# A change to a kernel

A Trainium2 kernel in raw Bass. Each change is traced through the code before it is run; then its result is given, and at the end why.

## The inputs

From the reference program:

~~~python
D_MODEL = 1024
BATCH = 1
SEQ = 512
DEPTH = 2
ATT_HEADS = 8
ATT_KV_HEADS = 2
HEAD_DIM = 64
IDX_HEADS = 8
IDX_DIM = 64
TOPK_MAX = 256
Q_BLOCK = 128
ROPE_THETA = 10000.0
RWKV_HEADS = 4
RWKV_HEAD = 64
RWKV_DECAY_LORA = 32
RWKV_A_LORA = 32
RWKV_MV_LORA = 32
RWKV_GATE_LORA = 64
RWKV_GN_EPS = 64e-5
GDN_HEADS = 4
GDN_HEAD = 64
GDN_CONV = 4
GDN_CHUNK = 64
D_FF = 2816
NORM_EPS = 1e-6
ATT_W = ATT_HEADS * HEAD_DIM
KV_W = ATT_KV_HEADS * HEAD_DIM
RWKV_W = RWKV_HEADS * RWKV_HEAD
GDN_W = GDN_HEADS * GDN_HEAD
MIX_W = ATT_W + RWKV_W + GDN_W
ATT_SPLITS = (ATT_W, KV_W, KV_W, IDX_HEADS * IDX_DIM, IDX_DIM, IDX_HEADS)
RWKV_SPLITS = (RWKV_W, RWKV_W, RWKV_W, RWKV_DECAY_LORA, RWKV_A_LORA, RWKV_GATE_LORA)
GDN_SPLITS = (GDN_W, GDN_W, GDN_W, GDN_W, GDN_HEADS, GDN_HEADS)
RWKV_IN = sum(RWKV_SPLITS)
GROUP_SPLITS = (sum(ATT_SPLITS), RWKV_IN, sum(GDN_SPLITS))
IN_W = sum(GROUP_SPLITS)
GRID_W = 64
CTX_LEN = 256
N_EVEN = (DEPTH + 1) // 2
N_ODD = DEPTH // 2
def setup_inputs(seed=0):
    out = dict(first_inputs(seed))
    for name, value in second_inputs(seed + 1).items():
        if name != "x":
            out[name + "_2"] = value
    return out
def setup_inputs(seed=0):
    import zlib
    import numpy as np
    out = dict(_drawn_inputs(seed))
    spreads = {}
    factors = {'att_q_norm': 8.0,
     'att_k_norm': 8.0,
     'rwkv_a0': 3.08,
     'rwkv_gn_w': 5.625,
     'rwkv_gn_b': 5.206,
     'rwkv_v0': 8.0,
     'rwkv_v_down': 7.233,
     'rwkv_v_up': 7.099,
     'gdn_o_norm': 4.679,
     'ctx_2': 6.401,
     'ada_b_2': 2.751,
     'norm1_g_2': 2.783,
     'norm2_g_2': 4.311,
     'q_norm_g_2': 8.0,
     'kv_norm_g_2': 8.0,
     'q_gain_2': 8.0,
     'k_gain_2': 8.0}
    for name, (base, spread) in spreads.items():
        noise = np.random.default_rng([zlib.crc32(name.encode()), seed]).standard_normal(out[name].shape)
        drawn = base * np.exp(spread * noise) if base else spread * noise
        out[name] = __import__('jax').numpy.asarray(drawn.astype(out[name].dtype))
    for name, factor in factors.items():
        out[name] = (out[name] * factor).astype(out[name].dtype)
    return out
~~~

## The kernel

This version passes the check below. Parts that the changes do not touch are left out, as marked.

~~~python
from contextlib import ExitStack
import numpy as np
import concourse.bass as bass
from concourse import mybir
P = 128
T = 512
D = 1024
KD = D // P
FF = 2816
NF = FF // P
DEPTH = 2
TB = T // P
CTX = 256
TK = T + CTX
HD = 64
QKD = 96
NORM_EPS = 1e-6
RING = 4
FFN_ORDER = (7, 4, 5, 6, 0, 1, 2, 3)
TILE = 1024
# ... lines 21 to 26 left out
ATT_TILES = 12
# ... lines 28 to 34 left out
BASE = {}
N_TILES = 0
for _name, _n in PHASES:
    BASE[_name] = N_TILES
# ... lines 39 to 41 left out
ADA_PER_FFN = ADA_TILES // 4
# ... lines 43 to 57 left out
CONSTS = [("ident", P), ("ones", P), ("ones_head", P), ("rot", P), ("cos", T), ("sin", T), ("strict", P), ("incl", P),
          ("causal_neg", P), ("decay_neg", P), ("sel_pair", 2 * P), ("sel_head", 4 * P), ("eps", 4), ("levels", N_LEVELS * P)]
CONSTS_2 = [("rot2", P), ("cos2", T), ("sin2", T)]
CONST_AT = {}
# ... lines 62 to 70 left out
EPS_NORM, EPS_L2, EPS_GN, EPS_ONE = range(4)
GN_EPS = 64e-5
# ... lines 73 to 78 left out
def build_program(nc, io, out):
# ... lines 80 to 82 left out
    with ExitStack() as ctx:
        def sb(name, shape, dt=F32):
            return ctx.enter_context(nc.sbuf_tensor(name, shape, dt))
        S = {}
        def sem(*names):
            for name in names:
                S[name] = ctx.enter_context(nc.semaphore(name))
# ... lines 90 to 93 left out
        w_hi = sb("w_hi", [P, RING, TILE], F32R)
        sil = sb("sil", [P, 2, T])
        sq = sb("sq", [P, 2, T])
        squares = (sq[:, 0, :], sq[:, 1, :], sil[:, 0, :], sil[:, 1, :])
        rtok = sb("rtok", [P, TB])
# ... lines 99 to 107 left out
        with nc.sbuf_tensor("w_raw", [P, RING, TILE], F32) as w_raw:
            pass
        w_lo = sb("w_lo", [P, RING, TILE], F32R)
        with nc.sbuf_tensor("core_mem", [P, 16, T], F32) as core_mem:
            pass
        h_hi = sb("h_hi", [P, KD, T], F32R)
        h_lo = sb("h_lo", [P, KD, T], F32R)
        with ExitStack() as ffn_scope:
            a_hi = ffn_scope.enter_context(nc.sbuf_tensor("a_hi", [P, NF, T], F32R))
            a_lo = ffn_scope.enter_context(nc.sbuf_tensor("a_lo", [P, NF, T], F32R))
            ada_raw = ffn_scope.enter_context(nc.sbuf_tensor("ada_raw", [P, 2, TILE], F32))
        with ExitStack() as mla_scope:
            def rounded(name, shape):
                return mla_scope.enter_context(nc.sbuf_tensor(name, shape, F32R))
# ... lines 122 to 128 left out
        mem = sb("mem", [P, 48, T])
        ps = ctx.enter_context(nc.psum_tensor("ps", [P, 8, T], F32))
        def const(name, lo=0, n=P):
            return consts[:, CONST_AT[name] + lo:CONST_AT[name] + lo + n]
        def param(name, c=0, n=1):
            return params[:, PARAM_AT[name] + c:PARAM_AT[name] + c + n]
# ... lines 135 to 139 left out
        def eps(which):
            return const("eps", which, 1)
# ... lines 142 to 145 left out
        U_KI, U_QI, U_K, U_Q, U_V, U_MISC = 0, 2, 6, 7, 1, 11
        U_Z, U_Y = 27, 29
        def att_unit(m):
            return {1: U_MISC, 11: U_V}.get(m, m)
# ... lines 150 to 172 left out
        HALF = T // 2
# ... lines 174 to 190 left out
        INDEX_PAIRS = [(n, c) for n in (3, 2, 1) for c in range(4)]
        FIRST_INDEX_TILE = 6
        def index_pair(tile):
# ... lines 194 to 199 stand in the diff
            return core_mem[:, S_P + i, :] if i < 2 else sq[:, i - 2, :]
        N_PAIRS = len(ITEMS) // 2
# ... lines 202 to 233 left out
        x_loaded = [ctx.enter_context(nc.semaphore(f"x_loaded{s}")) for s in range(2)]
        w_loaded = [ctx.enter_context(nc.semaphore(f"w_loaded{s}")) for s in range(RING)]
# ... lines 236 to 241 stand in the diff
        sem("proj_out", "rot_ready", "roped", "head_sq", "head_sum", "head_std", "head_inv", "head_spread", "head_done")
        sem("wi_ready", "v_ready", "v_out", "index_ready", "relu_ready", "score_added", "bonus_taken")
        sem("s_ready", "max_ready", "p_ready", "p_turned", "pt_out", "pv_done", "o_taken", "ot_ready", "y_att_out")
        sem("shifted", "lora_in", "lora_ready", "gates_ready", "decay_in", "decay_ready", "kk_in", "vf_moved", "vd_ready", "vd_out",
            "vu_ready", "v_gate", "bonus_in", "bonus_sum", "rwkv_ready", "turned", "turned_out")
        sem("conv_ready", "conv_act", "sp_in", "sp_exp", "sp_ln", "g_ready", "beta_ready", "g_turned", "g_taken", "spread_ready", "spread_taken", "eg_ready", "dt_ready",
            "kd_ready", "gdn_ready")
        sem("gram_ready", "gram_taken", "small_ready", "diagonal_ready", "diagonal_spread", "t1_ready", "t1_out", "dx_ready", "merged16", "merged32", "merged64", "a_gram_ready", "a_gram_out",
            "r_ready", "r_out", "u_ready", "u_out", "y_ready", "y_out", "s_next", "s_out")
        sem("mean_ready", "centred")
        sem("ctx_loaded", "consts2_loaded", "ctx_sq", "ctx_sum", "ctx_std", "ctx_f", "ctx_hi", "ctx_ready", "ctx_out",
# ... lines 253 to 255 left out
        block = ctx.enter_context(nc.Block())
        @block.sync
        def _(sp):
            first, last = 2 * P, CONST_AT["eps"]
            half = KD // 2
            x_t = io["x_t"].rearrange("(k p) t -> p k t", p=P)
            sp.dma_start(x[:, 0:half, :], x_t[:, 0:half, :]).then_inc(x_loaded[0], 16)
            sp.dma_start(consts[:, 0:first], io["consts"][:, 0:first]).then_inc(S["basics_loaded"], 16)
# ... lines 264 to 266 left out
            sp.dma_start(x[:, half:, :], x_t[:, half:, :]).then_inc(x_loaded[1], 16)
            for s in range(RING):
                sp.dma_start(w_raw[:, s, :], io["tiles"][s]).then_inc(w_loaded[s], 16)
            sp.dma_start(consts[:, first:last], io["consts"][:, first:last]).then_inc(S["consts_loaded"], 16)
# ... lines 271 to 274 left out
            with sp.Fori(1, stream_tiles // RING) as i:
                for s in range(RING):
                    sp.wait_ge(S["w_used"], RING * i + (s + 1 - RING))
                    sp.dma_start(w_raw[:, s, :], io["tiles"][RING * i + s]).then_inc(w_loaded[s], 16)
            sp.wait_ge(S["x_ready"], KD * sum(n.startswith("ffn") or n.endswith("_out") or "mix_out" in n for n in run))
# ... lines 280 to 283 left out
        def _(pool):
            with pool.Fori(0, stream_tiles // RING) as i:
                for s in range(RING):
                    pool.wait_ge(S["w_hi_ready"], RING * i + (s + 1))
                    nc.gpsimd.tensor_tensor(w_lo[:, s, :], w_raw[:, s, :], w_hi[:, s, :].bitcast(F32),
                                            ALU.subtract).then_inc(S["w_lo_ready"], 1)
        @block.scalar
        def _(act):
            seen = {}
            def due(name, n=1):
                seen[name] = seen.get(name, 0) + n
                return seen[name]
            def link(ins):
                ins.then_inc(S["act_order"], 1)
                act.wait_ge(S["act_order"], due("act_order"))
            def round_tile(t, i=None, step=RING):
                if i is None and t >= stream_tiles:
                    return
                turn = t // RING + 1
                act.wait_ge(w_loaded[t % RING], 16 * turn if i is None else 16 * i + 16 * turn)
                nc.scalar.activation(w_hi[:, t % RING, :], w_raw[:, t % RING, :], ACT.Copy).then_inc(S["w_hi_ready"], 1)
            def square_x(n, k, updates):
                if updates:
                    act.wait_ge(S["x_ready"], KD * (updates - 1) + n + 1)
                else:
                    act.wait_ge(x_loaded[k // (KD // 2)], 16)
# ... lines 310 to 316 stand in the diff
                        round_tile(n - 3)
                if between:
                    between()
                act.wait_ge(S["ss_ready"], seen["sq_slot"])
                nc.scalar.activation(rtok[:, :], ps[:, 7, 0:TB], ACT.Sqrt, scale=1.0 / D, bias=eps(EPS_NORM)).then_inc(S["std_ready"], 1)
# ... lines 322 to 347 stand in the diff
                        loaded = due("cond_loaded", 16)
                    load_ada(ADA_PER_FFN * n)
# ... lines 350 to 367 stand in the diff
                down = base + 2 * NF
                for t in range(down, down + 2):
                    round_tile(t + 4)
                with act.Fori(0, 2) as i:
                    for r in range(RING):
                        round_tile(down + 6 + r, i)
                for t in range(down + 10, down + 13):
                    round_tile(t + 4)
                if n < 2 * DEPTH + 1:
                    if n < 4:
# ... lines 378 to 384 stand in the diff
            act.wait_ge(S["basics_loaded"], 48)
            seen["late_tiles"] = range(2, RING)
            def head_roots(bank, chunks, scale, which_eps):
                act.wait_ge(S["head_sum"], due("head_sum"))
                n = 2 * TB * chunks
# ... lines 390 to 396 stand in the diff
                    for x in range(2):
                        i = due("relu") - 1
                        act.wait_ge(S["index_ready"], i + 1)
                        if i >= 2:
                            act.wait_ge(S["score_added"], i - 1)
# ... lines 402 to 409 stand in the diff
                        nc.scalar.activation(mem[:, 33 + m - U_K, :], mem[:, m, :], ACT.Square).then_inc(S["head_sq"], 1)
                    if index_pair(m) is not None:
                        index_relus(index_pair(m))
                base = BASE[f"rec_in{l}"]
                for m in range(REC_TILES):
# ... lines 415 to 419 left out
                    act.wait_ge(S["w_used"], base + m + 1)
                    nc.scalar.activation(rec_out(m), ps[:, m % 2, :], ACT.Copy).then_inc(S["proj_out"], 1)
                    if m == 0:
                        act.wait_ge(S["v_ready"], l + 1)
                        nc.scalar.activation(mem[:, 45, :], ps[:, 7, :], ACT.Copy).then_inc(S["v_out"], 1)
# ... lines 425 to 532 left out
            def core_step(l, n):
# ... lines 534 to 555 left out
                if n:
                    act.wait_ge(S["u_ready"], b)
                    nc.scalar.activation(C_U, ps[:, 0, :], ACT.Copy).then_inc(S["u_out"], 1)
                if n < TB:
                    for g in range(2):
                        act.wait_ge(S["dx_ready"], merge_turn(b, 6, g) + 1)
                        inv_t = heads(inv_t_units(n)[:, g, :])
                        nc.scalar.activation(inv_t[0:HD, :, HD:P], ps[0:HD, 4 + g, HALF:T].rearrange("p (h t) -> p h t", h=4), ACT.Copy).then_inc(S["merged64"], 1)
                if n + 1 < TB:
                    spread_diagonal(l, n + 1)
                if n:
                    act.wait_ge(S["y_ready"], b)
                    at = (n - 1) * P
                    by_pair = lambda first: ps[:, first:first + 5:4, 0:P]
                    nc.scalar.activation(rw[:, 0:2, 1 + at:1 + at + P], by_pair(2), ACT.Copy)
                    nc.scalar.activation(mem[:, 37:39, blk(n - 1)], by_pair(3), ACT.Copy).then_inc(S["y_out"], 1)
            def post(l, updates):
# ... lines 573 to 576 left out
                round_h((0, 1))
                head_roots(4, 2, 1.0 / HD, EPS_NORM)
                round_h((2, 3))
# ... lines 580 to 586 stand in the diff
                    act.wait_ge(S["x_ready"], KD * updates)
                    act.dma_start(ctx_x, io["ctx_t"].rearrange("(k p) t -> p k t", p=P)).then_inc(S["ctx_loaded"], 16)
                norm_x(order, updates, load_ctx, lambda k: ada_col(0, 0, k))
                act.wait_ge(S["ctx_loaded"], 16)
                nc.scalar.activation(ctx_sq, ctx_x, ACT.Square).then_inc(S["ctx_sq"], 1)
                for m in range(6):
                    if m == 2:
                        act.wait_ge(S["ctx_sum"], 1)
                        nc.scalar.activation(mem2[:, CTX_STD, 0:CTX], ps[:, 6, 0:CTX], ACT.Sqrt, scale=1.0 / D, bias=eps(EPS_NORM)).then_inc(S["ctx_std"], 1)
                        act.wait_ge(S["ctx_f"], 1)
                        nc.scalar.activation(hc_hi[:, :, :], ctx_x, ACT.Copy).then_inc(S["ctx_hi"], 1)
                    act.wait_ge(S["w_used"], base + m + 1)
                    bank = ps[:, m % 2, :]
                    out = cq[:, m, :] if m < 3 else ckv[:, m - 3, 0:T] if m < 5 else kpe[:, 0:T]
                    nc.scalar.activation(out, bank, ACT.Copy).then_inc(S["proj_out"], 1)
                    if m >= 3:
                        out = ckv[:, m - 3, T:TK] if m < 5 else kpe[:, T:TK]
                        nc.scalar.activation(out, ps[:, 2 + m % 2, 0:CTX], ACT.Copy).then_inc(S["ctx_out"], 1)
                    round_tile(base + m + 4)
                act.wait_ge(S["proj_out"], due("proj_out", 6))
# ... lines 607 to 609 left out
                def conv_tile(m):
                    act.wait_ge(S["w_used"], base + m + 1)
                    j, part = (m - 6) // 3, (m - 6) % 3
                    if part == 0:
                        if j >= 2:
                            act.wait_ge(S["u_taken"], j - 1)
                        nc.scalar.activation(mem2[:, j % 2, :], ps[:, 0, :], ACT.Copy).then_inc(S["c_out"], 1)
# ... lines 617 to 620 left out
                nc.scalar.activation(head_tok[:, TB:TB + KB], ps[:, 4, TB:TB + KB], ACT.Sqrt, scale=1.0 / 256, bias=eps(EPS_NORM)).then_inc(S["lat_std"], 1)
# ... lines 622 to 670 left out
                scale = float(QKD ** -0.5)
# ... lines 672 to 702 left out
            updates, order = 0, range(KD)
            for name in run:
                l = int(name[-1]) if name[-1].isdigit() else None
                if name.startswith("ffn"):
                    ffn(l, order, updates, (lambda k: ada_col(l - 4, 3, k)) if l >= 4 else None)
                    updates, order = updates + 1, FFN_ORDER
# ... lines 709 to 712 left out
                if name.startswith("mix_out"):
                    recurrences(l, updates)
                    updates, order = updates + 1, range(KD)
                if name == "mla_out":
                    mla(order, updates)
                    updates, order = updates + 1, range(KD)
                if name == "fourier_out":
                    fourier(order, updates)
                    updates, order = updates + 1, range(KD)
        @block.vector
        def _(dve):
            seen = {}
            def due(name, n=1):
                seen[name] = seen.get(name, 0) + n
                return seen[name]
            def link(ins):
                ins.then_inc(S["dve_order"], 1)
                dve.wait_ge(S["dve_order"], due("dve_order"))
            def split_h(chunks, make, shift=None):
                todo, before = None, seen.get("h_hi_ready", 0)
                for n, k in enumerate(list(chunks) + [None]):
# ... lines 734 to 756 stand in the diff
                raw = ada_raw[:, r, :]
                at = 2 * i + (ADA_PER_FFN * n + r)
                column = slice(at, at + 1) if isinstance(i, int) else bass.ds(at, 1)
                if conditions == 2:
                    spare = mem[:, 2 * NF - 4:2 * NF - 2, :].rearrange("p s t -> p (s t)")
# ... lines 762 to 776 stand in the diff
                        if n < 4:
                            ada_tile(n, j, i, conditions)
# ... lines 779 to 785 stand in the diff
                        ada_tile(n, j, NF // 2, 1)
                    lo = ADA_PER_FFN * n
                    dve.wait_ge(S["ada_used"], lo + ADA_PER_FFN + 1)
                    for c, tiles in ((0, ADA_PER_FFN), (1, 2 * both)):
                        if tiles:
                            ins = nc.vector.tensor_tensor(ada[:, c, lo:lo + tiles], ada[:, c, lo:lo + tiles], param("ada_b", lo, tiles), ALU.add)
                    link(ins)
                for half in (1, 0):
                    for d, k in enumerate(FFN_ORDER[4 - 4 * half:8 - 4 * half]):
                        if d < 3:
                            dve.wait_ge(S["down_added"], 3 * (NF * n + (NF // 2) * (2 - half) - 1) + d + 1)
# ... lines 797 to 802 stand in the diff
            dve.wait_ge(S["basics_loaded"], 48)
            for loaded in x_loaded:
                dve.wait_ge(loaded, 16)
            def rope(unit, cos, sin, rows=slice(0, P), temp=38):
# ... lines 807 to 810 left out
                link(nc.vector.tensor_tensor(mem[rows, unit, :], mem[rows, unit, :], cos, ALU.mult))
                nc.vector.tensor_tensor(mem[rows, unit, :], mem[rows, unit, :], t, ALU.add).then_inc(S["roped"], 1)
            def head_inverse(chunks, count):
                dve.wait_ge(S["head_std"], due("head_std"))
                n = 2 * TB * count
                link(nc.vector.reciprocal(head_tok[:, 0:n], head_tok[:, 0:n]))
# ... lines 817 to 829 stand in the diff
                dve.wait_ge(S["wi_ready"], l + 1)
                link(nc.vector.tensor_scalar(stat[:, ST_WI:ST_WI + 32], ps[:, 7, 0:32], float(8 ** -0.5 * HD ** -0.5), None, ALU.mult))
                V = nc.vector
# ... lines 833 to 839 left out
                for p, (n, c) in enumerate(INDEX_PAIRS):
# ... lines 841 to 859 left out
                for s in range(7):
                    if s < 5:
                        gain = param(f"att_k{l}" if s == 0 else f"att_q{l}")
                        dve.wait_ge(S["head_spread"], due("head_spread"))
                        nc.vector.scalar_tensor_tensor(mem[:, U_K + s, :], mem[:, U_K + s, :], gain, ps[:, 4 + s % 2, :], ALU.mult, ALU.mult).then_inc(S["head_done"], 1)
# ... lines 865 to 1088 left out
            def core_step(l, n):
# ... lines 1090 to 1092 left out
                half = slice(0, HALF), slice(HALF, T)
# ... lines 1094 to 1098 left out
                def a_grams():
                    pair = lambda ap: ap.rearrange("p (h t) -> p h t", h=2)
                    both = lambda mask: const(mask).unsqueeze(1).to_broadcast([P, 2, P])
# ... lines 1102 to 1111 left out
                def next_state():
                    pairs = lambda ap: ap.rearrange("p (c d) -> p c d", c=2)
# ... lines 1114 to 1140 left out
            def post(l):
# ... lines 1142 to 1150 left out
                V.scalar_tensor_tensor(o, o, param(f"o_norm{l}"), ps[:, 4:6, :], ALU.mult, ALU.mult).then_inc(S["head_done"], 1)
# ... lines 1152 to 1155 left out
                for c in range(2):
                    ins = V.tensor_scalar(y[:, c, :], y[:, c, :], param(f"gn_w{l}", c), param(f"gn_b{l}", c), ALU.mult, ALU.add)
                link(ins)
                link(V.tensor_tensor(y, y, mem[:, 9:11, :], ALU.add))
                def make(k, slot):
                    if k < 6:
                        return V.tensor_tensor(slot, y[:, k - 4, :], mem[:, 43 + k - 4, :], ALU.mult)
                    return V.tensor_tensor(slot, o[:, k - 6, :], mem[:, U_Z + k - 6, :], ALU.mult)
                split_h(range(4, KD), make)
                base = BASE[f"mix_out{l}"]
# ... lines 1166 to 1171 stand in the diff
                for k in range(KD):
                    dve.wait_ge(S["w_used"], base + k + 1)
                    nc.vector.scalar_tensor_tensor(x[:, k, :], ps[:, (k - 1) % KD, :], ada_col(layer, 2, k), x[:, k, :], ALU.mult, ALU.add).then_inc(S["x_ready"], 1)
            def mla():
                V = nc.vector
                modulate(0, 0, param("mix_g", 2 * KD, KD))
                modulate(0, 0, param("mix_g", 2 * KD, KD), 1, 1)
                norm_x(lambda k: gmod[:, 0, k:k + 1], lambda k: ada_col(0, 0, k))
# ... lines 1180 to 1189 left out
                V.tensor_tensor(hc_lo[:, :, :], ctx_x, hc_hi[:, :, :].bitcast(F32), ALU.subtract).then_inc(S["ctx_ready"], 1)
                dve.wait_ge(S["ctx_ready"], 1)
                dve.wait_ge(S["proj_out"], due("proj_out", 6))
# ... lines 1193 to 1196 left out
                for w, (factor, lat, hi, lo, gain, width) in enumerate(((ps[:, 4, :], cq, cq_hi, cq_lo, "mla_qn", 3),
# ... lines 1198 to 1203 left out
                    V.tensor_tensor(lo[:, :, :], lat, hi[:, :, :].bitcast(F32), ALU.subtract).then_inc(S["lat_ready"], 1)
# ... lines 1205 to 1241 left out
                scale = float(QKD ** -0.5)
# ... lines 1243 to 1300 left out
        def _(pe):
            seen = {}
            def due(name, n=1):
                seen[name] = seen.get(name, 0) + n
                return seen[name]
# ... lines 1306 to 1310 left out
            def linear_tile(bank, t, i=None, step=RING):
                pe.wait_ge(S["w_lo_ready"], t + 1 if i is None else step * i + (t + 1))
                for k in range(KD):
                    ins = products(bank, t % RING, k * P, h_hi[:, k, :], h_lo[:, k, :], k == 0, k == KD - 1)
                ins.then_inc(S["w_used"], 1)
            def first_tiles(t, banks=(0, 1), order=range(KD)):
                pe.wait_ge(S["w_lo_ready"], t + 2)
                for n, k in enumerate(order):
                    pe.wait_ge(S["h_hi_ready"], due("h_ready"))
                    for r in range(2):
                        block, slot = slice(k * P, (k + 1) * P), (t + r) % RING
                        nc.tensor.matmul(ps[:, banks[r], :], w_hi[:, slot, block], h_hi[:, k, :], start=(n == 0), stop=False, skip_group_check=True)
                        nc.tensor.matmul(ps[:, banks[r], :], w_lo[:, slot, block], h_hi[:, k, :], start=False, stop=False, skip_group_check=True)
                    pe.wait_ge(S["h_ready"], seen["h_ready"])
                    for r in range(2):
                        block, slot = slice(k * P, (k + 1) * P), (t + r) % RING
                        ins = nc.tensor.matmul(ps[:, banks[r], :], w_hi[:, slot, block], h_lo[:, k, :], start=False, stop=(n == KD - 1), skip_group_check=True)
                        if n == KD - 1:
                            ins.then_inc(S["w_used"], 1)
            def sum_chunk(n):
                pe.wait_ge(S["sq_ready"], due("sq_ready"))
                for j in range(TB):
                    ins = nc.tensor.matmul(ps[:, 7, j:j + 1], squares[n % len(squares)][:, j * P:(j + 1) * P], const("ones", 0, 1),
                                           start=(n == 0 and j == 0), stop=(n == KD - 1), skip_group_check=True)
                ins.then_inc(S["ss_ready"], 1)
                seen["early"] = n + 1
            def sum_squares():
# ... lines 1338 to 1357 stand in the diff
                down = base + 2 * NF
                def down_tile(half, pair, i=None):
                    t = down + (1 - half) * (NF // 2) + pair
                    turn = 0 if i is None else RING * i
                    pe.wait_ge(S["w_lo_ready"], turn + (t + 1))
                    if half:
                        pe.wait_ge(S["a_ready"], 2 * turn + (NF * n + 2 * pair + 4))
                    for d, c in enumerate(FFN_ORDER[4 - 4 * half:8 - 4 * half]):
# ... lines 1366 to 1369 left out
                        ins.then_inc(S["down_added"] if d < 3 else S["w_used"], 1)
                for half in (1, 0):
                    if half == 0:
                        pe.wait_ge(S["af_ready"], NF * n + NF + 2)
# ... lines 1374 to 1392 left out
            def head_norms(chunks, sums, banks):
                pe.wait_ge(S["head_sq"], due("head_sq"))
                head_sums(chunks, sums).then_inc(S["head_sum"], 1)
                pe.wait_ge(S["head_inv"], due("head_inv"))
                for chunk, bank in zip(chunks, banks):
# ... lines 1398 to 1400 left out
                return [mem[:, u, :] for u in units]
            def attention(l):
# ... lines 1403 to 1409 stand in the diff
                        pe.wait_ge(S["roped"], r - 1)
                    nc.tensor.matmul(ps[:, 2 + r % 2, :], const("rot"), mem[:, unit, :], start=True, stop=True).then_inc(S["rot_ready"], 1)
# ... lines 1412 to 1414 left out
                roped0 = seen.get("roped", 0)
                def index_scores(p):
# ... lines 1417 to 1421 left out
                        pe.wait_ge(S["relu_ready"], done)
                    for x in range(2):
# ... lines 1424 to 1436 stand in the diff
                    if 4 <= m < 8:
                        rot(U_QI + m - 4)
# ... lines 1439 to 1442 left out
                due("proj_out", ATT_TILES)
                base = BASE[f"rec_in{l}"]
                first = seen["proj_out"]
                head0 = seen.get("head_done", 0)
                for m in range(REC_TILES):
                    pe.wait_ge(S["proj_out"], first + m - 1)
                    linear_tile(ps[:, m % 2, :], base + m)
                    if m == 0:
                        pe.wait_ge(S["proj_out"], first)
# ... lines 1452 to 1625 left out
            def core_step(l, n):
# ... lines 1627 to 1635 left out
                both = lambda u: mem[:, u, blk(last)]
                slot = lambda ru, hh, j: ru[:, P * j + HD * hh:P * j + HD * hh + HD]
# ... lines 1638 to 1760 left out
            def mla():
                base = BASE["mla_in"]
                first = seen["proj_out"]
# ... lines 1764 to 1871 left out
                items = [(n, h) for n in range(TB) for h in range(8)]
# ... lines 1873 to 1958 left out
def _ffn_tiles(gate, up, down):
    g, u = _tiles(gate), _tiles(up)
    both = np.stack([g, u], 1).reshape(2 * NF, P, TILE)
# ... lines 1962 to 2038 left out
def _consts():
# ... lines 2040 to 2042 left out
    half = HD // 2
# ... lines 2044 to 2055 left out
    c["eps"] = np.tile(np.array([[NORM_EPS, L2_EPS, GN_EPS, 1.0]]), (P, 1))
    first = np.concatenate([np.asarray(c[n], f32) for n, _ in CONSTS], 1)
# ... lines 2058 to 2092 left out
~~~

## The check

Each version is built for the chip and then run in the instruction-level simulator with its race detector on. The run must end, and the outputs must be finite and agree with the reference within bounds. A version can fail by a data race, a semaphore race, a deadlock, NaN or inf, wrong values, a read of memory that it has not written, or a refusal by the build. The simulator fills memory that was never written with NaN and refuses most reads of bytes that still belong to an earlier tile.

## Change 1, to the kernel above

~~~diff
--- before.py
+++ after.py
@@ -194,6 +194,19 @@
             p = tile - FIRST_INDEX_TILE
             return p if 0 <= p < len(INDEX_PAIRS) else None
         FROM_LAST = (KD - 1, *range(KD - 1))
+        RAW_NEXT = {"ffn0": "att_in0", "mix_out0": "ffn1", "ffn1": "ffn2", "ffn2": "att_in1", "mix_out1": "ffn3"}
+        RAW = {after: name for name, after in RAW_NEXT.items()}
+        def raw_parts(name):
+            if RAW[name].startswith("ffn"):
+                return h_hi, h_lo
+            return a_lo[:, 6:6 + KD, :], a_lo[:, 6 + KD:6 + 2 * KD, :]
+        def raw_order(name):
+            return FFN_ORDER if RAW[name].startswith("ffn") else tuple(range(KD))
+        def raw_gain(name, k):
+            n = int(name[-1])
+            return param("ffn_g" if name.startswith("ffn") else "mix_g", KD * n + k)
+        def raw_rstd(name):
+            return mem[:, 27 if name.startswith("ffn") else 47, :]
         ATT_ORDER = (0, 3, 2, 1)
         ITEMS = [(n, c, hh) for n in ATT_ORDER for c in range(4) for hh in range(2)]
         def probs_unit(i):
@@ -236,6 +249,7 @@
         ada_loaded = [ctx.enter_context(nc.semaphore(f"ada_loaded{s}")) for s in range(2)]
         sem("basics_loaded", "consts_loaded", "w_hi_ready", "w_lo_ready", "w_used", "out_stored")
         sem("sq_ready", "ss_ready", "std_ready", "rtok_ready", "rstd_ready", "hf_ready", "h_hi_ready", "h_ready", "x_ready")
+        sem("raw_hi", "raw_lo", "raw_used", "rstd_out", "raw_scaled", "raw_evened")
         sem("silu_ready", "af_ready", "a_hi_ready", "a_ready", "down_added")
         sem("cond_loaded", "cond_ready", "ada_used")
         sem("dve_order", "act_order")
@@ -310,7 +324,34 @@
                 if due("sq_slot") > len(squares):
                     act.wait_ge(S["ss_ready"], seen["sq_slot"] - len(squares))
                 nc.scalar.activation(squares[n % len(squares)], x[:, k, :], ACT.Square).then_inc(S["sq_ready"], 1)
+            def raise_raw(name, k):
+                nc.scalar.activation(raw_parts(name)[0][:, k, :], x[:, k, :], ACT.Copy, scale=raw_gain(name, k)).then_inc(S["raw_hi"], 1)
+            def norm_raw(name, updates):
+                order, base = raw_order(name), BASE[name]
+                for n in range(seen.pop("early"), KD):
+                    square_x(n, order[n], updates)
+                todo = order[seen.pop("raw_early"):]
+                for k in todo[:len(todo) // 2]:
+                    raise_raw(name, k)
+                act.wait_ge(S["ss_ready"], seen["sq_slot"])
+                nc.scalar.activation(rtok[:, :], ps[:, 7, 0:TB], ACT.Sqrt, scale=1.0 / D, bias=eps(EPS_NORM)).then_inc(S["std_ready"], 1)
+                for k in todo[len(todo) // 2:]:
+                    raise_raw(name, k)
+                for t in seen.pop("late_tiles"):
+                    round_tile(t)
+                act.wait_ge(S["rstd_ready"], due("rstd_ready"))
+                nc.scalar.activation(raw_rstd(name), ps[:, 7, :], ACT.Copy).then_inc(S["rstd_out"], 1)
+                for n, k in enumerate(order):
+                    act.wait_ge(S["hf_ready"], due("hf_ready"))
+                    if n < KD - 1:
+                        act.wait_ge(S["raw_used"], due("raw_used"))
+                    else:
+                        act.wait_ge(S["w_used"], base + 2)
+                    nc.scalar.activation(h_hi[:, k, :], sil[:, n % 2, :], ACT.Copy).then_inc(S["h_hi_ready"], 1)
+                    if n in (4, 6):
+                        round_tile(base + 4 + (n - 4) // 2)
             def norm_x(order, updates, between=None, shift=None):
+                due("rstd_ready")
                 for n in range(seen.pop("early", 0), KD):
                     square_x(n, order[n], updates)
                     if not updates and 3 <= n < 5:
@@ -322,26 +363,33 @@
                 for t in seen.pop("late_tiles"):
                     round_tile(t)
                 round_h(range(KD), shift)
-            def round_out(base, updates):
+            def round_out(base, updates, after=None):
                 for k in range(KD - 1):
                     round_tile(base + k + 4)
                     if k:
                         square_x(k - 1, k - 1, updates + 1)
+                        if after:
+                            raise_raw(after, k - 1)
+                seen["raw_early"] = KD - 2
                 seen["early"] = KD - 2
                 seen["late_tiles"] = [base + KD - 1 + 4]
             def round_h(chunks, shift=None):
-                for k in chunks:
+                for n, k in enumerate(chunks):
                     act.wait_ge(S["hf_ready"], due("hf_ready"))
                     if shift is None:
-                        ins = nc.scalar.activation(h_hi[:, k, :], sil[:, k % 2, :], ACT.Copy)
+                        ins = nc.scalar.activation(h_hi[:, k, :], sil[:, n % 2, :], ACT.Copy)
                     else:
-                        ins = nc.scalar.activation(h_hi[:, k, :], sil[:, k % 2, :], ACT.Identity, bias=shift(k))
+                        ins = nc.scalar.activation(h_hi[:, k, :], sil[:, n % 2, :], ACT.Identity, bias=shift(k))
                     ins.then_inc(S["h_hi_ready"], 1)
             def load_ada(q):
                 act.dma_start(ada_raw[:, q % 2, :], io["ada_tiles"][q]).then_inc(ada_loaded[q % 2], 16)
             def ffn(n, order, updates, shift=None):
-                base = BASE[f"ffn{n}"]
-                norm_x(order, updates, shift=shift)
+                name = f"ffn{n}"
+                base, raw, after = BASE[name], name in RAW, RAW_NEXT.get(name)
+                if raw:
+                    norm_raw(name, updates)
+                else:
+                    norm_x(order, updates, shift=shift)
                 if n < 4:
                     for c, row in enumerate(cond_rows(n)):
                         act.dma_start(row, io["cond"][c].partition_broadcast(P)).then_inc(S["cond_loaded"], 16)
@@ -350,18 +398,27 @@
                     act.wait_ge(S["cond_loaded"], loaded)
                     for row in cond_rows(n):
                         nc.scalar.activation(row, row, ACT.Silu).then_inc(S["cond_ready"], 1)
-                with act.Fori(0, NF // 2) as i:
+                def pairs(i):
                     for j in range(2):
-                        act.wait_ge(S["w_used"], base + 4 * i + (2 * j + 2))
+                        from_raw = raw and isinstance(i, int) and j == 0
                         act.wait_ge(S["a_ready"], NF * n + 2 * i + (j + 1))
-                        nc.scalar.activation(sil[:, j, :], ps[:, 2 * j, :], ACT.Silu).then_inc(S["silu_ready"], 1)
-                        round_tile(base + 4 + 2 * j, i)
-                        round_tile(base + 5 + 2 * j, i)
+                        if from_raw:
+                            act.wait_ge(S["raw_scaled"], due("raw_scaled"))
+                            nc.scalar.activation(sil[:, 0, :], sil[:, 0, :], ACT.Silu).then_inc(S["silu_ready"], 1)
+                        else:
+                            act.wait_ge(S["w_used"], base + 4 * i + (2 * j + 2))
+                            nc.scalar.activation(sil[:, j, :], ps[:, 2 * j, :], ACT.Silu).then_inc(S["silu_ready"], 1)
+                            round_tile(base + 4 + 2 * j, i)
+                            round_tile(base + 5 + 2 * j, i)
                         if n < 4:
                             act.wait_ge(S["ada_used"], ADA_PER_FFN * n + 2 * i + (j + 1))
                             act.dma_start(ada_raw[:, 1 - j, :], io["ada_tiles"][2 * i + (ADA_PER_FFN * n + j + 1)]).then_inc(ada_loaded[1 - j], 16)
                         act.wait_ge(S["af_ready"], NF * n + 2 * i + (j + 3))
                         nc.scalar.activation(a_hi[:, 2 * i + j, :], sil[:, j, :], ACT.Copy).then_inc(S["a_hi_ready"], 1)
+                if raw:
+                    pairs(0)
+                with act.Fori(int(raw), NF // 2) as i:
+                    pairs(i)
                 if n < 4:
                     act.wait_ge(S["ada_used"], ADA_PER_FFN * n + NF + 1)
                     load_ada(ADA_PER_FFN * n + NF + 1)
@@ -378,7 +435,10 @@
                         act.wait_ge(S["ada_used"], ADA_PER_FFN * (n + 1) + 1)
                     for c in range(KD // 2):
                         square_x(c, FFN_ORDER[c], updates + 1)
-                    seen["early"] = KD // 2
+                    if after:
+                        for c in range(KD // 2):
+                            raise_raw(after, FFN_ORDER[c])
+                    seen["early"] = seen["raw_early"] = KD // 2
                 for t in range(down + 13, down + NF - 1):
                     round_tile(t + 4)
                 seen["late_tiles"] = [down + NF - 1 + 4]
@@ -390,7 +450,7 @@
                 nc.scalar.activation(head_tok[:, 0:n], ps[:, bank, 0:n], ACT.Sqrt, scale=scale, bias=eps(which_eps)).then_inc(S["head_std"], 1)
             def attention(l, order, updates):
                 base = BASE[f"att_in{l}"]
-                norm_x(order, updates)
+                norm_raw(f"att_in{l}", updates)
                 def index_relus(p):
                     n = INDEX_PAIRS[p][0]
                     w = (n + 1) * P
@@ -402,8 +462,9 @@
                         nc.scalar.activation(mem[:, 43 + x, 0:w], ps[:, 5 + x, 0:w], ACT.Relu).then_inc(S["relu_ready"], 1)
                 for m in range(ATT_TILES):
                     act.wait_ge(S["w_used"], base + m + 1)
-                    nc.scalar.activation(mem[:, att_unit(m), :], ps[:, m % 2, :], ACT.Copy).then_inc(S["proj_out"], 1)
-                    round_tile(base + m + 4)
+                    nc.scalar.activation(mem[:, att_unit(m), :], ps[:, 4 + m if m < 2 else m % 2, :], ACT.Copy).then_inc(S["proj_out"], 1)
+                    if m >= 2:
+                        round_tile(base + m + 4)
                     done = due("proj_out")
                     if U_K <= m < U_K + 5:
                         act.wait_ge(S["proj_out"], done)
@@ -580,7 +641,7 @@
                 act.wait_ge(S["head_spread"], due("head_spread"))
                 head_roots(2, 2, 1.0 / HD, EPS_GN)
                 round_h(range(4, KD))
-                round_out(BASE[f"mix_out{l}"], updates)
+                round_out(BASE[f"mix_out{l}"], updates, RAW_NEXT[f"mix_out{l}"])
             def mla(order, updates):
                 base = BASE["mla_in"]
                 def load_ctx():
@@ -734,23 +795,32 @@
                     if k is not None:
                         if n >= 2:
                             dve.wait_ge(S["h_ready"], before + n - 1)
-                        make(k, sil[:, k % 2, :]).then_inc(S["hf_ready"], 1)
+                        make(k, sil[:, n % 2, :]).then_inc(S["hf_ready"], 1)
                     if todo is not None:
                         dve.wait_ge(S["h_hi_ready"], due("h_hi_ready"))
-                        slot, hi = sil[:, todo % 2, :], h_hi[:, todo, :].bitcast(F32)
+                        slot, hi = sil[:, (n - 1) % 2, :], h_hi[:, todo, :].bitcast(F32)
                         if shift is None:
                             ins = nc.vector.tensor_tensor(h_lo[:, todo, :], slot, hi, ALU.subtract)
                         else:
                             ins = nc.vector.scalar_tensor_tensor(h_lo[:, todo, :], slot, shift(todo), hi, ALU.add, ALU.subtract)
                         ins.then_inc(S["h_ready"], 1)
                     todo = k
-            def norm_x(gain, shift=None):
+            def lower_raw(name, k):
+                hi, lo = raw_parts(name)
+                dve.wait_ge(S["raw_hi"], due("raw_hi"))
+                nc.vector.scalar_tensor_tensor(lo[:, k, :], x[:, k, :], raw_gain(name, k), hi[:, k, :].bitcast(F32), ALU.mult, ALU.subtract).then_inc(S["raw_lo"], 1)
+            def norm_x(gain, shift=None, raw=None):
+                todo = raw_order(raw)[seen.pop("raw_early"):] if raw else ()
+                for k in todo[:len(todo) // 2]:
+                    lower_raw(raw, k)
                 dve.wait_ge(S["std_ready"], due("std_ready"))
                 nc.vector.reciprocal(rtok[:, :], rtok[:, :]).then_inc(S["rtok_ready"], 1)
+                for k in todo[len(todo) // 2:]:
+                    lower_raw(raw, k)
                 dve.wait_ge(S["rstd_ready"], due("rstd_ready"))
                 def make(k, slot):
                     return nc.vector.scalar_tensor_tensor(slot, x[:, k, :], gain(k), ps[:, 7, :], ALU.mult, ALU.mult)
-                split_h(range(KD), make, shift)
+                split_h(raw_order(raw) if raw else range(KD), make, shift)
             def ada_tile(n, r, i, conditions):
                 dve.wait_ge(S["cond_ready"], seen["cond_ready"])
                 dve.wait_ge(ada_loaded[r], 16 * i + 16 * (ADA_PER_FFN // 2 * n + 1))
@@ -762,15 +832,24 @@
                     nc.vector.scalar_tensor_tensor(spare, raw, 1.0, cond_rows(n)[1], ALU.mult, ALU.mult, accum_out=ada[:, 1, column])
                 nc.vector.scalar_tensor_tensor(raw, raw, 1.0, cond_rows(n)[0], ALU.mult, ALU.mult, accum_out=ada[:, 0, column]).then_inc(S["ada_used"], 1)
             def ffn(n, gain, shift, gate):
-                base = BASE[f"ffn{n}"]
-                norm_x(gain, shift)
+                name = f"ffn{n}"
+                base, raw, after = BASE[name], name in RAW, RAW_NEXT.get(name)
+                norm_x(gain, shift, name if raw else None)
                 both = ADA_CTX // 2 if n == 0 else 0
                 if n < 4:
                     seen["cond_ready"] = seen.get("cond_ready", 0) + len(cond_rows(n))
                 def activations(i, conditions):
                     for j in range(2):
-                        dve.wait_ge(S["silu_ready"], NF * n + 2 * i + (j + 1))
-                        nc.vector.tensor_tensor(sil[:, j, :], sil[:, j, :], ps[:, 2 * j + 1, :], ALU.mult).then_inc(S["af_ready"], 1)
+                        if raw and isinstance(i, int) and j == 0:
+                            dve.wait_ge(S["rstd_out"], due("rstd_out"))
+                            dve.wait_ge(S["w_used"], base + 2)
+                            nc.vector.tensor_tensor(sil[:, 0, :], ps[:, 0, :], raw_rstd(name), ALU.mult).then_inc(S["raw_scaled"], 1)
+                            dve.wait_ge(S["silu_ready"], NF * n + 1)
+                            link(nc.vector.tensor_tensor(sil[:, 0, :], sil[:, 0, :], ps[:, 1, :], ALU.mult))
+                            nc.vector.tensor_tensor(sil[:, 0, :], sil[:, 0, :], raw_rstd(name), ALU.mult).then_inc(S["af_ready"], 1)
+                        else:
+                            dve.wait_ge(S["silu_ready"], NF * n + 2 * i + (j + 1))
+                            nc.vector.tensor_tensor(sil[:, j, :], sil[:, j, :], ps[:, 2 * j + 1, :], ALU.mult).then_inc(S["af_ready"], 1)
                         dve.wait_ge(S["a_hi_ready"], NF * n + 2 * i + (j + 1))
                         nc.vector.tensor_tensor(a_lo[:, 2 * i + j, :], sil[:, j, :], a_hi[:, 2 * i + j, :].bitcast(F32),
                                                 ALU.subtract).then_inc(S["a_ready"], 1)
@@ -779,7 +858,9 @@
                 if both:
                     with dve.Fori(0, both) as i:
                         activations(i, 2)
-                with dve.Fori(both, NF // 2) as i:
+                if raw:
+                    activations(0, 1)
+                with dve.Fori(max(both, int(raw)), NF // 2) as i:
                     activations(i, 1)
                 if n < 4:
                     for j in range(ADA_PER_FFN - NF):
@@ -797,6 +878,10 @@
                         else:
                             dve.wait_ge(S["w_used"], base + 2 * NF + (NF // 2) * (2 - half))
                         nc.vector.scalar_tensor_tensor(x[:, k, :], ps[:, k, :], gate(k), x[:, k, :], ALU.mult, ALU.add).then_inc(S["x_ready"], 1)
+                    if half and after:
+                        for k in FFN_ORDER[0:KD // 2]:
+                            lower_raw(after, k)
+                seen["raw_early"] = KD // 2
             nc.vector.memset(stat[:, 0:100], 0.0).then_inc(S["af_ready"], 2)
             nc.vector.memset(stat[:, 100:150], 0.0).then_inc(S["a_ready"], 2)
             nc.vector.memset(stat[:, 150:200], 0.0).then_inc(S["ada_used"], 1)
@@ -817,13 +902,19 @@
                 wide = chunks.rearrange("p u (c d) -> p (u c) d", d=HD)
                 nc.vector.tensor_copy(wide, head_tok[:, 0:n].unsqueeze(2).to_broadcast([P, n, HD])).then_inc(S["head_inv"], 1)
             def attention(l):
-                norm_x(lambda k: param("mix_g", KD * l + k))
+                norm_x(lambda k: param("mix_g", KD * l + k), raw=f"att_in{l}")
                 nc.vector.memset(rw[:, :, 0:1], 0.0)
                 nc.vector.memset(cv[:, :, 0:3], 0.0)
                 nc.vector.memset(state[:, :, :], 0.0).then_inc(S["s_out"], 1)
                 cos, sin = const("cos", 0, T), const("sin", 0, T)
                 first = seen.get("proj_out", 0)
-                dve.wait_ge(S["proj_out"], first + 1)
+                dve.wait_ge(S["proj_out"], first + 2)
+                dve.wait_ge(S["rstd_out"], due("rstd_out"))
+                rstd = raw_rstd(f"att_in{l}")
+                for unit in (U_KI, U_MISC):
+                    ins = nc.vector.tensor_tensor(mem[:, unit, :], mem[:, unit, :], rstd, ALU.mult)
+                ins.then_inc(S["raw_evened"], 1)
+                dve.wait_ge(S["raw_evened"], l + 1)
                 rope(U_KI, cos, sin)
                 for j in range(4):
                     rope(U_QI + j, cos, sin)
@@ -1166,6 +1257,9 @@
                 for k in range(KD):
                     dve.wait_ge(S["w_used"], base + k + 1)
                     V.tensor_tensor(x[:, k, :], x[:, k, :], ps[:, (k - 1) % KD, :], ALU.add).then_inc(S["x_ready"], 1)
+                    if 0 < k < KD - 1:
+                        lower_raw(RAW_NEXT[f"mix_out{l}"], k - 1)
+                seen["raw_early"] = KD - 2
             def modulate(layer, part, gain, which=0, slot=0):
                 link(nc.vector.scalar_tensor_tensor(gmod[:, slot, :], ada_cols(layer, part + 1, which), 1.0, gain, ALU.add, ALU.mult))
             def add_gated(base, layer):
@@ -1338,20 +1432,52 @@
                 for n in range(seen.get("early", 0), KD):
                     sum_chunk(n)
                 seen["early"] = 0
+                spread_rstd()
+            def spread_rstd():
                 pe.wait_ge(S["rtok_ready"], due("rtok_ready"))
                 for j in range(TB):
                     ins = nc.tensor.matmul(ps[:, 7, j * P:(j + 1) * P], rtok[:, j:j + 1].to_broadcast([P, P]), const("ident"), start=True, stop=True)
                 ins.then_inc(S["rstd_ready"], 1)
+            def raw_tiles(name, banks):
+                (hi, lo), t = raw_parts(name), BASE[name]
+                for n in range(seen.get("early", 0), KD - 1):
+                    sum_chunk(n)
+                pe.wait_ge(S["w_lo_ready"], t + 2)
+                for n, k in enumerate(raw_order(name)):
+                    block = slice(k * P, (k + 1) * P)
+                    pe.wait_ge(S["raw_hi"], due("raw_chunk"))
+                    for r in range(2):
+                        nc.tensor.matmul(ps[:, banks[r], :], w_hi[:, (t + r) % RING, block], hi[:, k, :], start=(n == 0), stop=False, skip_group_check=True)
+                        nc.tensor.matmul(ps[:, banks[r], :], w_lo[:, (t + r) % RING, block], hi[:, k, :], start=False, stop=False, skip_group_check=True)
+                    pe.wait_ge(S["raw_lo"], seen["raw_chunk"])
+                    for r in range(2):
+                        ins = nc.tensor.matmul(ps[:, banks[r], :], w_hi[:, (t + r) % RING, block], lo[:, k, :], start=False, stop=(n == KD - 1), skip_group_check=True)
+                        if n == KD - 1:
+                            ins.then_inc(S["w_used"], 1)
+                    if n < KD - 1:
+                        ins.then_inc(S["raw_used"], 1)
+                    if n == 0:
+                        sum_chunk(KD - 1)
+                        seen["early"] = 0
+                    if n == 2:
+                        spread_rstd()
             def ffn(n):
-                base = BASE[f"ffn{n}"]
-                sum_squares()
+                name = f"ffn{n}"
+                base, raw = BASE[name], name in RAW
+                if not raw:
+                    sum_squares()
                 def up_pair(i, j):
                     pe.wait_ge(S["af_ready"], NF * n + 2 * i + (j + 1))
                     linear_tile(ps[:, 2 * j, :], base + 2 * j, i)
                     linear_tile(ps[:, 2 * j + 1, :], base + 2 * j + 1, i)
                 pe.wait_ge(S["af_ready"], NF * n + 1)
-                first_tiles(base)
-                up_pair(0, 1)
+                if raw:
+                    raw_tiles(name, (0, 1))
+                    pe.wait_ge(S["af_ready"], NF * n + 2)
+                    first_tiles(base + 2, (2, 3), raw_order(name))
+                else:
+                    first_tiles(base)
+                    up_pair(0, 1)
                 with pe.Fori(1, NF // 2) as i:
                     for j in range(2):
                         up_pair(i, j)
@@ -1403,7 +1529,6 @@
                 base = BASE[f"att_in{l}"]
                 first = seen.get("proj_out", 0)
                 rot0 = seen.get("rot", 0)
-                sum_squares()
                 def rot(unit):
                     r = due("rot") - 1
                     if r - rot0 >= 2:
@@ -1424,13 +1549,14 @@
                         rows = slice(HD * x, HD * x + HD)
                         nc.tensor.matmul(ps[:, 5 + x, 0:(n + 1) * P], mem[rows, U_QI + c, blk(n)], mem[rows, U_KI, 0:(n + 1) * P],
                                          start=True, stop=True).then_inc(S["index_ready"], 1)
-                first_tiles(base)
-                for m in range(2, ATT_TILES):
+                raw_tiles(f"att_in{l}", (4, 5))
+                first_tiles(base + 2, (0, 1), raw_order(f"att_in{l}"))
+                for m in range(4, ATT_TILES):
                     pe.wait_ge(S["proj_out"], first + m - 1)
                     linear_tile(ps[:, m % 2, :], base + m)
-                    if m == 2:
+                    if m == 4:
+                        pe.wait_ge(S["raw_evened"], l + 1)
                         rot(U_KI)
-                    if m == 3:
                         for n in range(TB):
                             ins = nc.tensor.transpose(ps[:, 7, 8 * n:8 * n + 8], mem[ROW_WI:ROW_WI + 8, U_MISC, blk(n)], const("ident")[0:8, 0:8])
                         ins.then_inc(S["wi_ready"], 1)
~~~

### Trace

1. The diff, in order.
- Helpers: `RAW_NEXT`, `RAW`, `raw_parts`, `raw_order`, `raw_gain`, `raw_rstd`. Six new semaphores.
- - ScalarE: `raise_raw`, `norm_raw`; `round_out` and `ffn` raise early; `round_h`, like VectorE's `split_h`, indexes `sil` by position; `ffn` peels `pairs(0)`; attention tiles 0 and 1 come from banks 4 and 5.
- VectorE: `lower_raw`; `norm_x(raw=)`; a scaled first activation; attention scales U_KI and U_MISC by rstd (`raw_evened`); `mix_out` lowers chunks.
- TensorE: `spread_rstd` split out; `raw_tiles`; `ffn` and attention start with raw tiles; `rot(U_KI)` and the wi transposes move to m == 4.

2. Placement. One T unit is 2048 bytes. a_hi (22 units), a_lo (22) and ada_raw (4) total 48 units, the size of `mem` declared after that scope closes. Hence a_lo[j] is mem 22+j and ada_raw is mem 44..47. Raw parts after mix_out are mem 28..35 and 36..43; rstd goes to mem 27 (a_lo[5]) or mem 47 (end of ada_raw slot 1).

3. Do raw writes destroy live data? After an ffn they go to h_hi/h_lo. `raise_raw` follows `square_x`, which waits for `x_ready`, which follows down tiles issued after every up tile's read of h. After mix_out they go to mem 28..43; make's reads of mem 43, 44 and U_Z are earlier VectorE work whose h chunks fed the finished matmuls. Both are ordered by `w_used`, then `x_ready`.

4. h_hi being both raw operand and normalised target: `norm_raw` waits `raw_used` for the first seven chunks, and `act.wait_ge(S["w_used"], base + 2)` for the eighth. `raw_used` sits on the last lo matmul of a chunk, so h_lo, written after `h_hi_ready`, is covered too. Seven increments meet seven `due` calls per phase.

5. Condition rows may share storage with sq or a_lo, and their definition is left out. Their DMA is issued after `norm_raw`, which has waited for all sums and for w_used base+2, so neither raw lo chunks 6 and 7 nor the squares are still needed.

6. Can the start deadlock? TensorE sums chunks early..6, then waits `w_lo_ready` t+2. Late tile is `down + NF - 1 + 4`, that is next base + 3 (likewise after mix_out), so tiles t and t+1 were rounded earlier. Chunk 0 was raised early (raw_early is 4 or 6). Its products run, then `sum_chunk(KD - 1)`, which releases the sqrt. Half of the remaining chunks are raised before that wait and half after; after an ffn, n = 0..5 precede and 6, 7 follow. At n == 2 `spread_rstd` needs only `rtok_ready`, which VectorE gives after lowering the first half. No cycle.

7. At n = 4 and 6, `round_tile(base+4)` and `base+5` need w_used base+1 and base+2. Those come from `raw_tiles`, which needs nothing later from ScalarE. Attention skips rounding for m < 2, then resumes at base+6; ffn skips it at i=0, j=0, then rounds base+6 and base+7. No tile is skipped or doubled.

8. Early lowering in ffn: VectorE waits `raw_hi` after half 1. ScalarE has by then rounded through down+16, needing w_used down+13; TensorE's second half uses banks 0..3 and does not need these VectorE lowers in the printed lines. In mix_out, lower k-1 waits for ScalarE, which needs w_used base+k+1, already awaited by VectorE for that k. These close.

9. Banks. For ffn2, raw tiles write banks 0 and 1 after summing positions 4..6, chunks 0, 1, 2, whose additions read those banks. For ffn1, bank (k-1)%8 gives 0 and 1 to k = 1, 2, finished before chunk 6 is summed. Attention uses banks 4 and 5, chunks at positions 1 and 2 of FFN_ORDER. Tile m=4 reuses bank 0 after `proj_out` first+3, which is m=2's copy.

10. First activation. `sil[:, 0, :]` is ps0*rstd; silu in place waits `raw_scaled`; VectorE waits NF*n+1, multiplies by ps1 with `link`, then by rstd. The result is right. `af_ready` NF*n+3 comes after both banks were read, so `up_pair(1, 0)` is safe. Ffn's mem 27 is rewritten as a_lo[5] only at i=2, j=1, by VectorE itself.

11. Attention. Tile 0 goes to U_KI, tile 1 to U_MISC (unit 11); both are scaled after `proj_out` first+2 and `rstd_out`. At m=4 TensorE waits `raw_evened` l+1 before rotating or transposing wi into bank 7, whose readers precede that event. `rot(U_QI)` at m=4 reads unit 2, complete at first+3. VectorE needs nothing from rot before `raw_evened`.

12. Index parity: non-raw ranges other than `FROM_LAST` start at an even k, so n%2 equals k%2 there, and for `FROM_LAST` both engines index by position; post's pairs (0,1), (2,3) agree with position too. Chunk order is `raw_order` on all three engines. The added `due("rstd_ready")` in ScalarE's `norm_x` keeps its count level.

13. Is bank 7 read by two engines at once? After `rstd_ready`, ScalarE copies `ps[:, 7, :]` into `raw_rstd(name)` while VectorE's make reads `ps[:, 7, :]`, and no semaphore orders them. The Trainium skill's PSUM page says that reads against reads by ScalarE and VectorE on one bank and quadrant collide on the chip. Both accesses are reads, so no byte is written by either and the values agree in any order. Whether the simulator's detector counts a pair of reads as a bank conflict is not shown. This stays the one open hazard.

14. Operand legality: Copy with a [P,1] scale fits an ACTIVATE, which takes per-partition pointer operands; STT takes SBUF inputs and a pointer scalar; F32R outputs match existing ones. VectorE takes at most one PSUM input in each new instruction.

15. Forecast: buffers, counts and waits close. The riskiest write is h_hi over raw operands, closed by the `raw_used` and w_used base+2 waits. The remaining doubt is the paired read of bank 7, a conflict only if reads count; a pass is the likelier result.

Verdict before the run: it passes the check (chance of passing: 69 in 100).

### Result

The version failed with a data race.

~~~text
PsumBankConflict: PSUM bank conflict (core 0): Activation READ(ps) and the earlier DVE READ(ps) both use PSUM bank 7, partitions 0-31, and nothing orders them: the earlier instruction is DVE instruction #125 and engine Activation is only synchronized with DVE instructions through #121.
Prior Instruction I-3358 : DVE TensorScalarPtr out=[dt.float32@sil_set+512:[[1024, 128], [1, 512]]] in=[dt.float32@x_set+2048:[[4096, 128], [1, 512]], dt.float32@params_set+52:[[297, 128], [1, 1]], dt.float32@ps_set+3584:[[4096, 128], [1, 512]]] op0=AluOpType.mult reverse0=False op1=AluOpType.mult reverse1=False apply_transpose=False is_tensor_scalar_addr=False is_scalar_tensor_tensor=True is_tensor_tensor_scan=False negate_second_output=False  update:S[hf_ready]++1
Current Instruction I-354 : ACT Activation wait:S[rstd_ready]>=2 out=[dt.float32@mem_set+24064:[[24576, 128], [1, 512]]] in=[dt.float32@ps_set+3584:[[4096, 128], [1, 512]], 0, 1, 0] func=ActivationFunctionType.Copy  update:S[rstd_out]++1
Prior Instruction Traceback:
  File 
~~~

## Trying a fix

Step 13 found this fault. Activation I-354, which waits `rstd_ready` >= 2 and writes mem offset 24064 (unit 47), is `norm_raw`'s copy for `att_in0`. DVE #125, I-3358, is `make` for chunk 4 (x offset 2048), beyond #121. The repair must order these bank 7 reads.

~~~diff
--- before.py
+++ after.py
@@ -819,4 +819,6 @@
                     lower_raw(raw, k)
                 dve.wait_ge(S["rstd_ready"], due("rstd_ready"))
+                if raw:
+                    dve.wait_ge(S["rstd_out"], due("rstd_out"))
                 def make(k, slot):
                     return nc.vector.scalar_tensor_tensor(slot, x[:, k, :], gain(k), ps[:, 7, :], ALU.mult, ALU.mult)
@@ -842,5 +844,4 @@
                     for j in range(2):
                         if raw and isinstance(i, int) and j == 0:
-                            dve.wait_ge(S["rstd_out"], due("rstd_out"))
                             dve.wait_ge(S["w_used"], base + 2)
                             nc.vector.tensor_tensor(sil[:, 0, :], ps[:, 0, :], raw_rstd(name), ALU.mult).then_inc(S["raw_scaled"], 1)
@@ -910,5 +911,4 @@
                 first = seen.get("proj_out", 0)
                 dve.wait_ge(S["proj_out"], first + 2)
-                dve.wait_ge(S["rstd_out"], due("rstd_out"))
                 rstd = raw_rstd(f"att_in{l}")
                 for unit in (U_KI, U_MISC):
~~~

In every raw phase VectorE now reads bank 7 only after ScalarE's copy. That copy needs `rstd_ready` and the late tile, but no `hf_ready`, so no cycle arises. Moving the two later waits keeps one `due` per phase. Space is unchanged. The remaining risk is a second fault hidden until now, above all in the left-out placement of the condition rows beside mem 27. Chance of passing: 80 in 100.

The patched version failed with a data race.

~~~text
RaceCondition: Single-core race (core 0)
WRITE(sil) without proper synchronization with prior op READ(sil) which is DVE instruction #854, but this WRITE is only synchronized with DVE instructions through #853.
Prior Instruction I-4678 : DVE TensorTensor wait:S[h_hi_ready]>=31 out=[dt.float32r@h_lo_set+3072:[[4096, 128], [1, 512]]] in=[dt.float32@sil_set:[[1024, 128], [1, 512]], dt.float32@h_hi_set+3072:[[4096, 128], [1, 512]]] op=AluOpType.subtract  update:S[h_ready]++1
Current Instruction I-4682 : DVE TensorTensor wait:S[w_used]>=103 out=[dt.float32@sil_set:[[1024, 128], [1, 512]]] in=[dt.float32@ps_set:[[4096, 128], [1, 512]], dt.float32@mem_set+13824:[[24576, 128], [1, 512]]] op=AluOpType.mult  update:S[raw_scaled]++1
~~~

### A second try, on top of the first

The bank 7 fault is gone: the run passes both `att_in0` and `ffn1`'s spread. It reaches a race that the first one hid. I-4682 is `activations(0, 1)` in `ffn1`: it waits `w_used` >= 103, reads mem offset 13824 (unit 27), and writes `sil[:, 0, :]`. I-4678, DVE #854, is `split_h`'s subtraction for chunk 6 (h_lo offset 3072). The `h_hi_ready` counts are 8 + 8 + 8 + 7 = 31, and position 6 uses slot 0. The last `h_ready` wait, before `make` for position 7, is older. The raw products' `w_used` needs no `h_ready`, whereas the old `silu_ready` followed products that read all of h. The change's new write must therefore wait for `h_ready` itself. The count equals `seen["h_hi_ready"]`, here 32. The second activation follows `first_tiles`, which waits for all chunks. The same line serves `ffn2`.

~~~diff
--- before.py
+++ after.py
@@ -844,4 +844,5 @@
                     for j in range(2):
                         if raw and isinstance(i, int) and j == 0:
+                            dve.wait_ge(S["h_ready"], seen["h_hi_ready"])
                             dve.wait_ge(S["w_used"], base + 2)
                             nc.vector.tensor_tensor(sil[:, 0, :], ps[:, 0, :], raw_rstd(name), ALU.mult).then_inc(S["raw_scaled"], 1)
~~~

The wait covers both last subtractions, so the write of `sil[:, 0, :]` follows #854. VectorE issued their increments earlier, and each finished chunk gives one `h_ready`, so the wait cannot hang. No space is used. The later writes of slot 0 in the activations follow `raw_scaled`, `silu_ready`, `link` or `a_ready`. What remains is a fault further on that this one hid: condition rows against mem 27, or `ffn2` with its permuted order. Chance of passing: 77 in 100.

The patched version passed the check.

The run confirms both orders together: `make` after ScalarE's copy, and the first write of `sil[:, 0, :]` after the subtractions. It tested the second wait only with the first, and the patched version was not run on a chip. The patch removes both reported faults. The first orders two engines' reads and is one that a chip would meet. The second is between two instructions of VectorE's own in-order queue, and no run here shows that a chip would let the later write pass the earlier read; that wait is shown only to meet the check's rule. The patch gives up the overlap of that copy with the first `make` calls. The wait for 32 also covers position 7, which used slot 1; 31 would cover the read in the message. No further place needs mending.

## Why change 1 failed

Two reads of one PSUM bank and quadrant by ScalarE and VectorE collide, by the Trainium skill's PSUM page. Overlapping reads raise `PSUM_COLLISION` there and mostly return wrong data, so on a chip wrong values are to be expected where they overlap. Before the change `make` had no such partner: ScalarE's square root read of bank 7 in `norm_x` came before `std_ready`, for which VectorE waits. VectorE issues `make` at positions 0 and 1 before its first wait on `h_hi_ready`, so nothing tied those reads to the new copy.

The second fault has another rule: the check does not take VectorE's program order as ordering a write after its own earlier read of the same bytes. A wait or an explicit drain must show that the read has completed. Before the change `silu_ready` gave that, because ScalarE first waited for `w_used` base + 2, which came from `first_tiles`, and `first_tiles` waits for `h_ready` of every chunk. `raw_tiles` waits for none.

The trace in hindsight. Step 13 found the exact pair and cited the rule, then wrote "Both accesses are reads, so no byte is written by either and the values agree in any order". That contradicts the page it cites, under which colliding readers get wrong data. It then treated the checker's view as unknown. The printed check does not name PSUM bank conflicts, but the cited page makes the pair a fault on the chip. Step 15 should have ranked this first, and its "buffers, counts and waits close" is false: the bank 7 reads and the first write of `sil[:, 0, :]` both lacked a wait.

Step 10's "The result is right" checked the arithmetic and the banks but not who had last read `sil[:, 0, :]`. The run of the first try showed that the check objects. The question to ask there was what `w_used` base + 2 still proves once `raw_tiles` gives it. The patched version answers with an `h_ready` wait of its own.

To carry over. When a change adds a second engine's read of a PSUM bank, check that a wait orders it against every other engine's access to that bank and quadrant, reads included; a wait by both engines for the same semaphore count does not order their reads against each other. When a change moves the source of a semaphore's increments, recheck each reuse of a buffer that relied on what the old source had waited for.
